# A change to a kernel

A Trainium2 kernel in raw Bass. Each change is traced through the code before it is run; then its result is given, and at the end why.

## The inputs

From the reference program:

~~~python
D_MODEL = 1024
BATCH = 1
SEQ = 256
DEPTH = 2
CHUNK = 64
Q_BLOCK = 128
PLE_DIM = 256
MLA_HEADS = 16
MLA_Q_LORA = D_MODEL // 2
MLA_KV_LORA = D_MODEL // 4
MLA_NOPE = 128
MLA_ROPE = 64
MLA_V = 128
ROPE_THETA = 10000.0
GLA_HEADS = 4
GLA_QK = D_MODEL // 2
GLA_VD = D_MODEL
GLA_DK = GLA_QK // GLA_HEADS
GLA_DV = GLA_VD // GLA_HEADS
GLA_GATE_RANK = 16
GLA_TAU = 16.0
D_FF = 2816
CONV_W = 3
N_MLA = (DEPTH + 1) // 2
N_GLA = DEPTH // 2
DN_ALPHA = (2 * DEPTH) ** 0.25
DN_BETA = (8 * DEPTH) ** -0.25
EPS = 1e-5
NEG_INF = -1e30
N_META = 16
N_A = DEPTH // 2
N_B = DEPTH - N_A
N_HEADS = 8
HEAD_DIM = D_MODEL // N_HEADS
CONV_WIDTH = 3
BLOCK = 128
PAD = (-N_META) % BLOCK
LN_EPS = 1e-5
DEEPNORM_ALPHA = (2 * DEPTH) ** 0.25
DEEPNORM_BETA = (8 * DEPTH) ** -0.25
NEG_INF_2 = -1e30
_drawn_inputs = setup_inputs
def setup_inputs(seed=0):
    out = dict(first_inputs(seed))
    for name, value in second_inputs(seed + 1).items():
        if name != "x":
            out[name + "_2"] = value
    return out
def setup_inputs(seed=0):
    import zlib
    import numpy as np
    out = dict(_drawn_inputs(seed))
    spreads = {}
    factors = {'mla_q_norm': 8.0,
     'mla_kv_norm': 8.0,
     'mla_w_uk': 2.784,
     'gla_b_a': 5.992,
     'gla_o_norm': 33.534,
     'ln1_g': 3.667,
     'ln1_b': 3.928,
     'ln2_g': 3.893,
     'ln2_b': 3.982,
     'ffn_conv_b': 8.0,
     'ple_b_gate': 54.844,
     'f_bias_2': 60.552}
    for name, (base, spread) in spreads.items():
        noise = np.random.default_rng([zlib.crc32(name.encode()), seed]).standard_normal(out[name].shape)
        drawn = base * np.exp(spread * noise) if base else spread * noise
        out[name] = __import__('jax').numpy.asarray(drawn.astype(out[name].dtype))
    for name, factor in factors.items():
        out[name] = (out[name] * factor).astype(out[name].dtype)
    return out
~~~

## The kernel

This version passes the check below. Parts that the changes do not touch are left out, as marked.

~~~python
from contextlib import ExitStack
import numpy as np
import concourse.bass as bass
from concourse import mybir
F32 = mybir.dt.float32
F32R = mybir.dt.float32r
I32 = mybir.dt.int32
ALU = mybir.AluOpType
ACT = mybir.ActivationFunctionType
AX_X = mybir.AxisListType.X
P = 128
D = 1024
KD = D // P
SEQ = 256
META = 16
T = META + SEQ
TOK = slice(META, T)
# ... lines 18 to 71 left out
VECS = [("q_norm", 4), ("kv_norm", 2), ("o_norm", 8), ("ln_g", 10 * 8), ("ln_b", 10 * 8),
# ... lines 73 to 96 left out
def build(nc, stream, xT, metaT, pT, pos, params, consts, causal, wa2, out):
    ctx = ExitStack()
    with ctx:
        def sb(name, shape, dt=F32):
            return ctx.enter_context(nc.sbuf_tensor(name, shape, dt))
        def sem(name):
            return ctx.enter_context(nc.semaphore(name))
# ... lines 104 to 119 left out
        acc1 = sb("acc1", [P, T])
# ... lines 121 to 128 left out
        ps = ctx.enter_context(nc.psum_tensor("ps", [P, 8, 512], F32))
# ... lines 130 to 140 left out
        def pcol(name, i=0):
            return par[:, COL[name] + i:COL[name] + i + 1]
# ... lines 143 to 200 left out
        row_mean = cols[:, 20:23]
# ... lines 202 to 217 left out
        dve_step = sem("dve_step")
# ... lines 219 to 223 left out
        mean_ready = sem("mean_ready")
        rstd_ready = sem("rstd_ready")
        mean_spread = sem("mean_spread")
# ... lines 227 to 230 left out
        normed = sem("normed")
        x_ready = sem("x_ready")
# ... lines 233 to 244 left out
        c_split = sem("c_split")
        kr_swapped = sem("kr_swapped")
        kr_ready = sem("kr_ready")
        q_copied = sem("q_copied")
        qr_copied = sem("qr_copied")
        qr_swapped = sem("qr_swapped")
        qr_ready = sem("qr_ready")
        k_copied = sem("k_copied")
        v_copied = sem("v_copied")
        scores = sem("scores")
        maxed = sem("maxed")
        exped = sem("exped")
        probs = sem("probs")
        turned = sem("turned")
        turned_sb = sem("turned_sb")
        mixed = sem("mixed")
        part_ready = sem("part_ready")
        gate_tap = sem("gate_tap")
        gate_conv = sem("gate_conv")
        gated = sem("gated")
        up_tap = sem("up_tap")
        h_ready = sem("h_ready")
        p_hi = sem("p_hi")
        p_split = sem("p_split")
        pp_copied = sem("pp_copied")
        sig_ready = sem("sig_ready")
        px_ready = sem("px_ready")
        aT_ready = sem("aT_ready")
        z_ready = sem("z_ready")
        ln_ready = sem("ln_ready")
        la_ready = sem("la_ready")
        suf_ready = sem("suf_ready")
        tot_ready = sem("tot_ready")
        ed_ready = sem("ed_ready")
        dec_ready = sem("dec_ready")
        gk_copied = sem("gk_copied")
        gv_copied = sem("gv_copied")
        gq_copied = sem("gq_copied")
        gr_ready = sem("gr_ready")
        kdec_ready = sem("kdec_ready")
        upd_ready = sem("upd_ready")
        state_ready = sem("state_ready")
        go_ready = sem("go_ready")
        go_bn = sem("go_bn")
        go_var = sem("go_var")
        go_std = sem("go_std")
        go_normed = sem("go_normed")
        go_turned = sem("go_turned")
        go_h = sem("go_h")
# ... lines 294 to 299 stand in the diff
        vT_copied = sem("vT_copied")
        vt_turned = sem("vt_turned")
        vs_copied = sem("vs_copied")
        f_logit = sem("f_logit")
        f_ln = sem("f_ln")
        c_ready = sem("c_ready")
        v_zeroed = sem("v_zeroed")
        q_spread = sem("q_spread")
        mask_ready = sem("mask_ready")
        cq_ready = sem("cq_ready")
        cq_copied = sem("cq_copied")
        aq_copied = sem("aq_copied")
        cols_of = {name: slice(0, T) if name in ("ffn2", "conv", "ffn3") else TOK for name in LN}
        pooled_of = {name: 6 if name == "gla" else 7 for name in LN}
        def each_unit(phase, body, n=None, first=0):
            n = n or dict(PHASES)[phase]
            base = BASE[phase] + first
            for i in range(n):
                body(base + i, (base + i) % BANKS, i, i // 2, i % BANKS)
        block = ctx.enter_context(nc.Block())
        @block.sync
        def _(sp):
            def load(u):
                sp.dma_start(raw[:, u % SLOTS, :], stream[SOURCE[u]:SOURCE[u] + 1, :, :].rearrange("a p n -> p (a n)")
                             ).then_inc(w_landed[u % SLOTS], 16)
            def load_x(half):
                k = slice(4 * half, 4 * half + 4)
                rows = slice(4 * half * P, (4 * half + 4) * P)
                sp.dma_start(x[:, k, TOK], xT[rows, :].rearrange("(k p) t -> p k t", p=P)).then_inc((in_x, in_x_end)[half], 16)
            load_x(0)
            load(0)
            load_x(1)
            load(1)
            load(2)
            load(3)
            sp.dma_start(posi, pos.partition_broadcast(P).rearrange("q a t -> q (a t)")).then_inc(in_pos, 16)
            sp.dma_start(con[:, :], consts).then_inc(in_con, 16)
            load(4)
            for b in range(2):
                sp.dma_start(icol[:, b:b + 1], pos[0, b * P:(b + 1) * P].rearrange("(p a) -> p a", a=1)).then_inc(in_pos, 16)
            for u in range(5, SLOTS):
                load(u)
            sp.dma_start(x[:, :, 0:META], metaT.rearrange("(k p) t -> p k t", p=P)).then_inc(in_meta, 16)
            sp.dma_start(par[:, :], params).then_inc(in_par, 16)
            for u in range(SLOTS, UNITS):
# ... lines 345 to 351 stand in the diff
        def _(act):
            def hi(u):
                if u < UNITS:
                    act.wait_ge(w_landed[u % SLOTS], 16 * (u // SLOTS + 1))
                    nc.scalar.activation(w_hi[:, u % SLOTS, :], raw[:, u % SLOTS, :], ACT.Copy).then_inc(w_hi_ready, 1)
            def hi_next(u):
                hi(u + AHEAD)
            steps = [0]
            def link(ins):
                steps[0] += 1
                ins.then_inc(act_step, 1)
                act.wait_ge(act_step, steps[0])
            def squares(k, tiles, cols):
                for n in tiles:
                    act.wait_ge(y_ready, KD * k + n + 1)
                    nc.scalar.activation(sq[:, n, cols], y[:, n, cols], ACT.Square).then_inc(sq_ready, 1)
            cell = [0]
            def spare(func):
                at = cell[0]
                cell[0] += 1
                nc.scalar.activation(idle[0:1, at:at + 1], ones1[0:1, 0:1], func)
            def warm(func):
                spare(func)
            def layer_norm(k, cw, after=None):
                blocks, rows = len(token_blocks(cw)), token_blocks(cw)[0][1]
                act.wait_ge(var_ready, k + 1)
# ... lines 378 to 384 stand in the diff
                                             bias=pcol("ln_b", KD * k + n)).then_inc(x_ready, 1)
                    if k < 9:
                        nc.scalar.activation(a_hi[:, n, cw], y[:, n, cw], ACT.Identity, scale=pcol("ln_g", KD * k + n),
                                             bias=pcol("ln_b", KD * k + n)).then_inc(x_hi_ready, 1)
            def exponentials(a, w0, w1, sm):
                at = 4 * (a % 2)
                act.wait_ge(maxed, a + 1)
                for b, part in ((0, slice(0, w0)), (1, slice(w0, w0 + w1))):
                    nc.scalar.activation(sm[:, sm_at(a), part], sm[:, sm_at(a), part], ACT.Exp,
                                         bias=cols[:, at + b:at + b + 1],
                                         accum_out=cols[:, at + 2 + b:at + 3 + b]).then_inc(exped, 1)
            def ffn(f):
                cw = ffn_cols(f)
                n_cols = cw.stop - cw.start
                conv = f in CONV_FFNS
                def up(u, slot, i, j, r):
                    jb = r // 2
                    if conv:
                        act.wait_ge(unit_done, u + 1)
                        tap, done = ((f_tg, gate_tap), (f_tu, up_tap))[r % 2]
                        nc.scalar.activation(tap[:, jb, 0:n_cols], ps[:, slot, 0:n_cols], ACT.Identity,
                                             scale=par[:, bass.ds(COL["conv_w"] + (3 * f + 2) * 2 * NF + i, 1)],
                                             bias=par[:, bass.ds(COL["conv_b"] + f * 2 * NF + i, 1)]).then_inc(done, 1)
                        hi_next(u)
                        if r % 2 == 0:
                            act.wait_ge(gate_conv, f * NF + j + 1)
                            nc.scalar.activation(f_act[:, jb, 0:n_cols], f_tg[:, jb, 0:n_cols],
                                                 ACT.Gelu_apprx_tanh).then_inc(gated, 1)
                    else:
                        hi_next(u)
                        if r % 2 == 0:
                            act.wait_ge(unit_done, u + 1)
                            nc.scalar.activation(f_act[:, jb, 0:n_cols], ps[:, slot, 0:n_cols], ACT.Silu).then_inc(gated, 1)
                    if r % 2 == 1:
                        act.wait_ge(h_ready, f * NF + j + 1)
                        nc.scalar.activation(h_hi[:, bass.ds(j, 1), cw], f_h[:, jb:jb + 1, 0:n_cols],
                                             ACT.Copy).then_inc(h_hi_ready, 1)
                def down(u, slot, i, j, r):
                    hi_next(u)
                warm(ACT.Gelu_apprx_tanh if conv else ACT.Silu)
                each_unit(f"up{f}", up)
                warm(ACT.Sqrt)
                if conv:
                    split_p(f)
                k = LN[f"ffn{f}"]
                last = BASE[f"down{f}"] + 21
                each_unit(f"down{f}", down, 10)
                squares(k, range(4), cw)
                hi_next(BASE[f"down{f}"] + 10)
                each_unit(f"down{f}", down, 10, 11)
# ... lines 435 to 443 left out
            def projected(l, i):
                u = BASE[f"proj{l}"] + i
                act.wait_ge(unit_done, u + 1)
                for b in range(2):
                    two = pp[:, 4 * i + 2 * b:4 * i + 2 * b + 2, :].rearrange("p a b -> p (a b)")
                    nc.scalar.activation(two, ps[:, 4 + b, :], ACT.Copy).then_inc(pp_copied, 1)
            def embedding(l):
                warm(ACT.Sigmoid)
                u = BASE[f"gate{l}"]
                for n in range(KD):
                    slot = (u + n) % BANKS
                    act.wait_ge(unit_done, u + n + 1)
                    nc.scalar.activation(f_act[:, n % 2, 0:SEQ], ps[:, slot, 0:SEQ], ACT.Sigmoid,
                                         bias=pcol("ple_b", KD * l + n)).then_inc(sig_ready, 1)
                    for m in ([n - 1] if 0 < n < KD - 1 else [n - 1, n] if n else []):
                        act.wait_ge(px_ready, KD * l + m + 1)
                        nc.scalar.activation(b_hi[:, m, TOK], x[:, m, TOK], ACT.Copy).then_inc(x_hi_ready, 1)
# ... lines 461 to 463 left out
            def split_p(l):
                act.wait_ge(in_p, 16 * (l + 1))
                for n in range(2):
                    nc.scalar.activation(b_hi[:, n, TOK], p_raw[:, n, :], ACT.Copy).then_inc(p_hi, 1)
# ... lines 468 to 475 left out
            warm(ACT.Copy)
            act.wait_ge(in_x, 16)
            for n in range(4):
                nc.scalar.activation(a_hi[:, n, TOK], x[:, n, TOK], ACT.Copy).then_inc(x_hi_ready, 1)
            hi(0)
            act.wait_ge(in_x_end, 16)
            for n in range(4, KD):
                nc.scalar.activation(a_hi[:, n, TOK], x[:, n, TOK], ACT.Copy).then_inc(x_hi_ready, 1)
# ... lines 484 to 486 left out
            for n in range(7):
                act.wait_ge(unit_done, u + n + 1)
                if n < 6:
                    nc.scalar.activation(c_raw[:, n, :], ps[:, (u + n) % BANKS, 0:SEQ], ACT.Copy).then_inc(c_copied, 1)
                    nc.scalar.activation(c_sq[:, n, :], ps[:, (u + n) % BANKS, 0:SEQ], ACT.Square).then_inc(c_copied, 1)
                else:
                    nc.scalar.activation(kr_raw, ps[:, (u + n) % BANKS, 0:SEQ], ACT.Copy).then_inc(c_copied, 1)
# ... lines 494 to 502 left out
            for n in range(6):
                act.wait_ge(c_normed, n + 1)
                nc.scalar.activation(b_hi[:, n, TOK], c_raw[:, n, :], ACT.Copy).then_inc(c_hi, 1)
            hi_next(u + 6)
            def two_tiles(dst, i, bank):
                return nc.scalar.activation(dst[:, 2 * i:2 * i + 2, :].rearrange("p a b -> p (a b)"), ps[:, bank, :], ACT.Copy)
# ... lines 509 to 518 left out
            def mla_value(u, i, banks):
                act.wait_ge(unit_done, u + 1)
                for m in range(2):
                    nc.scalar.activation(vm[:, m, 512 * i:512 * i + 512], ps[:, banks[m], :], ACT.Copy).then_inc(v_copied, 1)
            warm(ACT.Exp)
            act.wait_ge(in_meta, 16)
            nc.scalar.activation(b_hi[:, :, 0:META], x[:, :, 0:META], ACT.Copy).then_inc(meta_split, 1)
# ... lines 526 to 544 left out
            for i in range(18):
# ... lines 546 to 560 left out
                if i < 16:
# ... lines 562 to 564 left out
                    nc.scalar.activation(pt_m[:, i % 2, :], ps[:, 6, 0:384], ACT.Copy).then_inc(turned_sb, 1)
                if 1 <= i <= 16:
                    act.wait_ge(mixed, i)
                    nc.scalar.activation(h_hi[:, i - 1, TOK], ps[:, 7, 0:SEQ], ACT.Copy).then_inc(h_hi_ready, 1)
# ... lines 569 to 587 left out
            for m in range(2):
                nc.scalar.activation(g_k[:, m, :], ps[:, m, :], ACT.Copy).then_inc(gk_copied, 1)
# ... lines 590 to 599 left out
            for m in range(2):
                nc.scalar.activation(g_v[:, m, 0:512], ps[:, 2 + m, :], ACT.Copy).then_inc(gv_copied, 1)
# ... lines 602 to 610 left out
            for m in range(2):
                nc.scalar.activation(g_v[:, m, 512:1024], ps[:, m, :], ACT.Copy).then_inc(gv_copied, 1)
            for i in range(4):
                u = BASE["gla_q"] + i
                act.wait_ge(unit_done, u + 1)
                nc.scalar.activation(g_q[:, i, :], ps[:, (u + 2) % BANKS, 0:SEQ], ACT.Copy, scale=GLA_SCALE).then_inc(gq_copied, 1)
                hi_next(u)
            def gate_r(n):
                act.wait_ge(unit_done, BASE["gla_r"] + n + 1)
                nc.scalar.activation(g_rs[:, n, :], ps[:, n % 2, 0:SEQ],
                                     ACT.Copy if n in (3, 4) else ACT.Silu).then_inc(gr_ready, 1)
# ... lines 622 to 624 left out
            def gla_high(t):
                act.wait_ge(go_h, t + 1)
                nc.scalar.activation(h_hi[:, t, TOK], g_h[:, t, :], ACT.Copy).then_inc(h_hi_ready, 1)
# ... lines 628 to 659 left out
            for i in range(24):
                u, n = BASE["conv_in"] + i, i // 3
                act.wait_ge(unit_done, u + 1)
                if i % 3 == 0:
                    nc.scalar.activation(f_tg[:, n % 2, :], ps[:, u % BANKS, 0:T], ACT.Copy).then_inc(cg_copied, 1)
                hi_next(u)
                if i % 3 == 2:
                    act.wait_ge(hc_ready, n + 1)
                    nc.scalar.activation(h_hi[:, n, :], f_h[:, n % 2, :], ACT.Copy).then_inc(h_hi_ready, 1)
# ... lines 669 to 672 left out
            for n in range(8):
                u = BASE["kv_k"] + n
                act.wait_ge(unit_done, u + 1)
                nc.scalar.activation(k_sh[:, n, :], ps[:, u % BANKS, 0:T], ACT.Copy).then_inc(ks_copied, 1)
                hi_next(u)
            for n in range(8):
# ... lines 679 to 682 left out
                nc.scalar.activation(vT[:, n % 2, :], ps[:, u % BANKS, 0:T], ACT.Copy).then_inc(vT_copied, 1)
# ... lines 684 to 686 left out
            nc.scalar.activation(f_z[0:8, :], ps[0:8, u % BANKS, 0:T], ACT.Identity, bias=pcol("f_bias")[0:8, :]).then_inc(f_logit, 1)
            link(nc.scalar.activation(f_t[0:8, :], ps[0:8, u % BANKS, 0:T], ACT.Abs, bias=pcol("f_bias")[0:8, :]))
# ... lines 689 to 695 left out
            def query(n):
                u = BASE["att_q"] + n
                act.wait_ge(unit_done, u + 1)
                nc.scalar.activation(a_q[:, n, :], ps[:, ATT_Q_BANK[n], 0:SEQ], ACT.Copy, scale=ATT_SCALE).then_inc(aq_copied, 1)
                if n < 7:
                    hi_next(u)
            def att_mixed(t):
                a = 16 + t
                act.wait_ge(mixed, a + 1)
                nc.scalar.activation(h_hi[:, t, TOK], ps[:, 2 + a % 2, 0:SEQ], ACT.Copy).then_inc(h_hi_ready, 1)
            for n in range(3):
                query(n)
            for i in range(-2, 9):
# ... lines 709 to 715 left out
                if 3 <= i:
                    att_mixed(i - 1)
                if 0 <= i < 8:
                    act.wait_ge(turned, a + 1)
                    if i >= 2:
                        act.wait_ge(mixed, a - 1)
                    nc.scalar.activation(pt_a[:, a % 2, :], ps[:, 6 + a % 2, 0:384], ACT.Copy).then_inc(turned_sb, 1)
                    nc.scalar.activation(ptm_a[:, a % 2, :], ps[:, 2 + a % 2, SEQ:512], ACT.Copy).then_inc(turned_sb, 1)
                if 1 <= i < 3:
                    att_mixed(i - 1)
                if 3 <= i < 6:
                    hi_next(BASE["att_o"] + i - 3)
            warm(ACT.Sqrt)
            squares(LN["att"], range(5), TOK)
            u = BASE["att_o"]
            hi_next(u + 3)
            squares(LN["att"], [5], TOK)
            hi_next(u + 4)
            hi_next(u + 5)
            squares(LN["att"], [6], TOK)
            hi_next(u + 6)
            squares(LN["att"], [7], TOK)
            hi_next(u + 7)
            layer_norm(LN["att"], TOK)
            ffn(5)
            layer_norm(LN["ffn5"], TOK)
        @block.gpsimd
        def _(pool):
            steps = [0]
            def sums(k, tiles, cw):
                for n in range(1, tiles):
                    pool.wait_ge(y_ready, KD * k + n + 1)
                    pool.wait_ge(sq_ready, KD * k + n + 1)
                    last = n == tiles - 1
                    for acc, src in ((acc1, y), (acc2, sq)):
                        first = src[:, 0, cw] if n == 1 else acc[:, cw]
                        ins = nc.gpsimd.tensor_tensor(acc[:, cw], first, src[:, n, cw], ALU.add)
                        ins.then_inc(sums_ready if last else pool_step, 1)
                    if not last:
                        steps[0] += 2
                        pool.wait_ge(pool_step, steps[0])
            for acc, first, last in ((acc1, 0, 4), (acc2, 4, 6)):
                for n in range(first + 1, last):
                    pool.wait_ge(c_copied, 2 * n + 2)
                    before = c_sq[:, first, :] if n == first + 1 else acc[:, TOK]
                    ins = nc.gpsimd.tensor_tensor(acc[:, TOK], before, c_sq[:, n, :], ALU.add)
                    ins.then_inc(c_pooled if n == last - 1 else pool_step, 1)
                    if n < last - 1:
                        steps[0] += 1
# ... lines 765 to 770 stand in the diff
                if u < UNITS:
                    dve.wait_ge(w_hi_ready, u + 1)
                    nc.vector.tensor_tensor(w_lo[:, u % SLOTS, :], raw[:, u % SLOTS, :], w_hi[:, u % SLOTS, :].bitcast(F32),
                                            ALU.subtract).then_inc(w_lo_ready, 1)
            def lo_next(u):
                lo(u + AHEAD)
            steps = [0]
            def link(*ins):
                steps[0] += 1
                ins[-1].then_inc(dve_step, 1)
                dve.wait_ge(dve_step, steps[0])
            def residual(k, n, bank, cw):
                nc.vector.scalar_tensor_tensor(y[:, n, cw], x[:, n, cw], ALPHA, ps[:, bank, 0:cw.stop - cw.start],
                                               ALU.mult, ALU.add).then_inc(y_ready, 1)
            def layer_norm(k, cw, split, covered=False):
                n_cols = cw.stop - cw.start
                blocks, rows = len(token_blocks(cw)), token_blocks(cw)[0][1]
                mean, spread = row_mean[0:rows, 0:blocks], row_var[0:rows, 0:blocks]
                def summed(bank, base):
                    return ps[0:rows, bank, base:base + blocks * P].rearrange("p (b w) -> p b w", w=P)[:, :, 0]
                dve.wait_ge(stats_ready, k + 1)
                nc.vector.tensor_scalar(mean, summed(6, 0), 1.0 / D, None, ALU.mult).then_inc(mean_ready, 1)
                dve.wait_ge(mean_ready, k + 1)
                link(nc.vector.tensor_tensor(spread, mean, mean, ALU.mult))
                link(nc.vector.scalar_tensor_tensor(spread, summed(*sum_place(cw)), 1.0 / D, spread, ALU.mult, ALU.subtract))
                nc.vector.tensor_scalar(spread, spread, 0.0, EPS, ALU.max, ALU.add).then_inc(var_ready, 1)
                def less_mean(n):
                    steps[0] += 1
                    nc.vector.tensor_tensor(y[:, n, cw], y[:, n, cw], ps[:, 7, 0:n_cols], ALU.subtract).then_inc(dve_step, 1)
                    return steps[0]
                lessened = []
                if not covered:
                    dve.wait_ge(mean_spread, k + 1)
                    lessened.append(less_mean(0))
                dve.wait_ge(std_ready, k + 1)
                nc.vector.reciprocal(spread, spread).then_inc(rstd_ready, 1)
                dve.wait_ge(mean_spread, k + 1)
                for n in range(len(lessened), 3):
# ... lines 809 to 815 stand in the diff
                    dve.wait_ge(normed, KD * k + 1)
                    steps[0] += 1
                    made = steps[0]
                    nc.vector.tensor_scalar(x[:, 0, cw], y[:, 0, cw], pcol("ln_g", KD * k), pcol("ln_b", KD * k),
                                            ALU.mult, ALU.add).then_inc(dve_step, 1)
                scaled(1)
                for n in range(KD):
                    if k < 9:
                        dve.wait_ge(x_hi_ready, X_SPLIT[split] + n + 1)
                        if n == 0:
# ... lines 826 to 835 stand in the diff
                dve.wait_ge(scores, a + 1)
                held = 2 if mla else 3
                if t >= held:
                    dve.wait_ge(turned, a - held + 1)
                if mla:
                    link(nc.vector.scalar_tensor_tensor(sm[:, sm_at(a), :], ps[:, bank, 0:w0 + w1], MLA_SCALE, mask,
                                                        ALU.mult, ALU.add))
                else:
                    nc.vector.scalar_tensor_tensor(sm[:, sm_at(a), 0:w0], ps[:, bank, 0:w0],
                                                   cq_col[:, 0, t:t + 1], mask[:, t, 0:w0], ALU.add, ALU.add)
                    link(nc.vector.scalar_tensor_tensor(sm[:, sm_at(a), w0:w0 + w1], ps[:, bank, w0:w0 + w1],
                                                        cq_col[:, 1, t:t + 1], mask[:, t, w0:w0 + w1],
                                                        ALU.add, ALU.add))
                nc.vector.tensor_reduce(cols[:, at:at + 1], sm[:, sm_at(a), 0:w0], AX_X, ALU.max, negate=True)
                nc.vector.tensor_reduce(cols[:, at + 1:at + 2], sm[:, sm_at(a), w0:w0 + w1], AX_X, ALU.max,
                                        negate=True).then_inc(maxed, 1)
            def normalized(a, w0, w1, sm):
                at = 4 * (a % 2)
                dve.wait_ge(exped, 2 * a + 2)
                link(nc.vector.reciprocal(cols[:, 8 + at:10 + at], cols[:, at + 2:at + 4]))
                nc.vector.tensor_scalar(sm[:, sm_at(a), 0:w0], sm[:, sm_at(a), 0:w0], cols[:, 8 + at:9 + at], None, ALU.mult)
                nc.vector.tensor_scalar(sm[:, sm_at(a), w0:w0 + w1], sm[:, sm_at(a), w0:w0 + w1],
                                        cols[:, 9 + at:10 + at], None, ALU.mult).then_inc(probs, 1)
            def mixed_low(a, h_count, n, bank):
                dve.wait_ge(h_hi_ready, h_count)
                nc.vector.tensor_tensor(h_lo[:, n, TOK], ps[:, bank, 0:SEQ], h_hi[:, n, TOK].bitcast(F32),
                                        ALU.subtract).then_inc(h_split, 1)
            def ffn(f):
                cw = ffn_cols(f)
                n_cols = cw.stop - cw.start
                conv = f in CONV_FFNS
                base = H_SPLIT[f"ffn{f}"]
                def taps(t, jb, slot, i, dve_count):
                    w = COL["conv_w"] + 3 * f * 2 * NF
                    nc.vector.scalar_tensor_tensor(t[:, jb, 1:SEQ], ps[:, slot, 0:SEQ - 1],
                                                   par[:, bass.ds(w + 2 * NF + i, 1)], t[:, jb, 1:SEQ],
                                                   ALU.mult, ALU.add).then_inc(tapped, 1)
                    dve.wait_ge(tapped, dve_count)
                    return nc.vector.scalar_tensor_tensor(t[:, jb, 2:SEQ], ps[:, slot, 0:SEQ - 2],
                                                          par[:, bass.ds(w + i, 1)], t[:, jb, 2:SEQ], ALU.mult, ALU.add)
                def up(u, slot, i, j, r):
                    jb = r // 2
                    if r % 2 == 0:
                        if conv:
                            dve.wait_ge(gate_tap, f * NF + j + 1)
                            taps(f_tg, jb, slot, i, f * 2 * NF + i + 1).then_inc(gate_conv, 1)
                        else:
                            dve.wait_ge(gated, f * NF + j + 1)
                        lo_next(u)
# ... lines 885 to 898 left out
                    nc.vector.tensor_tensor(h_lo[:, bass.ds(j, 1), cw], f_h[:, jb:jb + 1, 0:n_cols],
                                            h_hi[:, bass.ds(j, 1), cw].bitcast(F32), ALU.subtract).then_inc(h_split, 1)
# ... lines 901 to 940 left out
            def head_mask(t):
                dve.wait_ge(q_spread, t + 1)
                nc.vector.tensor_tensor(mask_c[:, t, 0:144], ps[:, 4 + t % 4, 0:144], mask_a[:, 0:144], ALU.add)
                nc.vector.tensor_tensor(mask_c[:, t, 144:416], ps[:, 4 + t % 4, 0:T], mask_a[:, 144:416], ALU.add).then_inc(mask_ready, 1)
            def embedding(l):
# ... lines 946 to 948 left out
                for n in range(KD):
                    dve.wait_ge(sig_ready, KD * l + n + 1)
                    link(nc.vector.tensor_tensor(f_act[:, n % 2, 0:SEQ], f_act[:, n % 2, 0:SEQ], pp[:, n, :], ALU.mult))
                    nc.vector.tensor_tensor(x[:, n, TOK], x[:, n, TOK], f_act[:, n % 2, 0:SEQ], ALU.add).then_inc(px_ready, 1)
                    if n < KD - 1:
                        lo_next(u + n)
                    for m in ([n - 1] if 0 < n < KD - 1 else [n - 1, n] if n else []):
                        dve.wait_ge(x_hi_ready, X_SPLIT[f"ple{l}"] + m + 1)
                        nc.vector.tensor_tensor(b_lo[:, m, TOK], x[:, m, TOK], b_hi[:, m, TOK].bitcast(F32),
                                                ALU.subtract).then_inc(x_split, 1)
# ... lines 959 to 965 left out
            def split_p(l):
                for n in range(2):
                    dve.wait_ge(p_hi, 2 * l + n + 1)
                    nc.vector.tensor_tensor(b_lo[:, n, TOK], p_raw[:, n, :], b_hi[:, n, TOK].bitcast(F32),
                                            ALU.subtract).then_inc(p_split, 1)
# ... lines 971 to 982 left out
            for n in range(KD):
# ... lines 984 to 986 left out
                nc.vector.tensor_tensor(a_lo[:, n, TOK], x[:, n, TOK], a_hi[:, n, TOK].bitcast(F32),
                                        ALU.subtract).then_inc(x_split, 1)
# ... lines 989 to 996 left out
            link(nc.vector.tensor_scalar(rope_a, cosT, float(1 / TWO_PI), MAGIC, ALU.mult, ALU.add))
            link(nc.vector.tensor_scalar(rope_a, rope_a, -MAGIC, None, ALU.add))
            for part in (6.28125, 1.93500518798828125e-3, float(TWO_PI - 6.28125 - 1.93500518798828125e-3)):
                link(nc.vector.scalar_tensor_tensor(cosT, rope_a, -part, cosT, ALU.mult, ALU.add))
            link(nc.vector.tensor_scalar(sinT, cosT, 3.1415925, -3.1415925, ALU.min, ALU.max))
            link(nc.vector.tensor_scalar(rope_b, cosT, float(np.pi / 2), float(TWO_PI), ALU.is_gt, ALU.mult))
            link(nc.vector.scalar_tensor_tensor(cosT, cosT, float(np.pi / 2), rope_b, ALU.add, ALU.subtract))
# ... lines 1004 to 1018 left out
            nc.vector.tensor_scalar(row_c[:, 0:2], c_summed[:, 0:2], 1.0 / 512, EPS, ALU.mult, ALU.add).then_inc(c_var, 1)
            nc.vector.tensor_scalar(row_c[:, 2:4], c_summed[:, 2:4], 1.0 / 256, EPS, ALU.mult, ALU.add).then_inc(c_var, 1)
# ... lines 1021 to 1024 left out
            for n in range(7):
                if n < 6:
                    g = pcol("q_norm", n) if n < 4 else pcol("kv_norm", n - 4)
                    nc.vector.scalar_tensor_tensor(c_raw[:, n, :], c_raw[:, n, :], g, ps[:, 6, SEQ * (n // 4):SEQ * (n // 4 + 1)],
                                                   ALU.mult, ALU.mult).then_inc(c_normed, 1)
                if n > 0:
                    dve.wait_ge(c_hi, n)
                    nc.vector.tensor_tensor(b_lo[:, n - 1, TOK], c_raw[:, n - 1, :], b_hi[:, n - 1, TOK].bitcast(F32),
                                            ALU.subtract).then_inc(c_split, 1)
# ... lines 1034 to 1040 left out
            nc.vector.tensor_tensor(krm[0:64, 0, :], kr_raw[0:64, :], qr_t[0:64, 0, :], ALU.add).then_inc(kr_ready, 1)
            nc.vector.tensor_tensor(krm[64:P, 1, :], kr_raw[64:P, :], qr_t[64:P, 0, :], ALU.add).then_inc(kr_ready, 1)
            def rope(half, i, bank):
                dve.wait_ge(qr_swapped, 2 * half + i + 1)
                for n in (2 * i, 2 * i + 1):
# ... lines 1046 to 1048 left out
                    nc.vector.tensor_tensor(qr[:, n, :], qr[:, n, :], qr_t[:, n, :], ALU.add).then_inc(qr_ready, 1)
# ... lines 1050 to 1061 left out
            nc.vector.tensor_tensor(b_lo[:, :, 0:META], x[:, :, 0:META], b_hi[:, :, 0:META].bitcast(F32),
                                    ALU.subtract).then_inc(meta_lo, 1)
# ... lines 1064 to 1068 left out
            for i in range(18):
# ... lines 1070 to 1076 left out
                if i >= 10:
                    n = i - 10
                    dve.wait_ge(unit_done, BASE["mla_oa"] + n + 1)
                    nc.vector.scalar_tensor_tensor(y[:, n, TOK], x[:, n, TOK], ALPHA, ps[:, MLA_O_BANK[n % 4], 0:SEQ],
                                                   ALU.mult, ALU.add).then_inc(part_ready, 1)
# ... lines 1082 to 1088 left out
            for i in range(8):
                dve.wait_ge(unit_done, u + i + 1)
                dve.wait_ge(part_ready, i + 1)
                nc.vector.tensor_tensor(y[:, i, TOK], y[:, i, TOK], ps[:, MLA_O_BANK[i % 4], 0:SEQ], ALU.add).then_inc(y_ready, 1)
# ... lines 1093 to 1101 left out
            for m in range(2):
                nc.vector.scalar_tensor_tensor(g_la[:, m, :], ps[:, 6 + m, :], 0.0, g_t[:, m, :],
                                               ALU.min, ALU.subtract).then_inc(la_ready, 1)
# ... lines 1105 to 1109 left out
            def state(c):
# ... lines 1111 to 1113 left out
                for hd in range(4):
# ... lines 1115 to 1117 left out
                    else:
# ... lines 1119 to 1122 left out
                        ins = nc.vector.scalar_tensor_tensor(g_S[c % 2][:, hd, :], g_S[(c - 1) % 2][:, hd, :],
                                                             g_dec[:, hd, c:c + 1], u_ps, ALU.mult, ALU.add)
# ... lines 1125 to 1131 left out
            def head_var(m):
# ... lines 1133 to 1136 left out
                nc.vector.tensor_scalar(g_rstd[:, m, :], g_mv[:, 4 * m:4 * m + 4, 1], EPS, None, ALU.add).then_inc(go_var, 1)
            def head_norm(m):
                dve.wait_ge(go_std, m + 1)
                link(nc.vector.reciprocal(g_rstd[:, m, :], g_rstd[:, m, :]))
                for hd in range(4):
                    nc.vector.tensor_scalar(g_on[:, m, hd * 256:(hd + 1) * 256], o_ps(m, hd), g_mv[:, 4 * m + hd, 0:1],
                                            g_rstd[:, m, hd:hd + 1], ALU.subtract, ALU.mult).then_inc(go_normed, 1)
            def head_gate(m, t):
# ... lines 1145 to 1147 left out
                return nc.vector.scalar_tensor_tensor(g_h[:, t, rows], ps[:, (6, 4)[m] + t // 4, (t % 4) * P:(t % 4 + 1) * P],
                                                      pcol("o_norm", t), g_rs[:, t, rows], ALU.mult, ALU.mult)
            def gla_low(t):
                dve.wait_ge(h_hi_ready, H_SPLIT["gla"] + t + 1)
                nc.vector.tensor_tensor(h_lo[:, t, TOK], g_h[:, t, :], h_hi[:, t, TOK].bitcast(F32),
                                        ALU.subtract).then_inc(h_split, 1)
# ... lines 1154 to 1193 left out
            for n in range(8):
# ... lines 1195 to 1201 left out
                link(nc.vector.tensor_scalar(f_tu[:, nb, :], f_tg[:, nb, :], pcol("sconv_w", 16 + n), None, ALU.mult))
                link(nc.vector.scalar_tensor_tensor(f_tu[:, nb, 1:T], f_tg[:, nb, 0:T - 1], pcol("sconv_w", 8 + n),
                                                    f_tu[:, nb, 1:T], ALU.mult, ALU.add))
                link(nc.vector.scalar_tensor_tensor(f_tu[:, nb, 2:T], f_tg[:, nb, 0:T - 2], pcol("sconv_w", n),
                                                    f_tu[:, nb, 2:T], ALU.mult, ALU.add))
# ... lines 1207 to 1210 left out
                nc.vector.tensor_tensor(h_lo[:, n, :], f_h[:, nb, :], h_hi[:, n, :].bitcast(F32),
                                        ALU.subtract).then_inc(h_split, 1)
# ... lines 1213 to 1230 left out
            link(nc.vector.scalar_tensor_tensor(f_z[0:8, :], f_z[0:8, :], 0.0, f_t[0:8, :], ALU.min, ALU.subtract))
            link(nc.vector.tensor_tensor_scan(cum_c[0:8, :], f_one[0:8, :], f_z[0:8, :], 0.0, ALU.mult, ALU.add))
# ... lines 1233 to 1249 left out
            for i in range(4):
                dve.wait_ge(unit_done, u + 2 * (i // 2) + 2)
                nc.vector.scalar_tensor_tensor(y[:, i, TOK], x[:, i, TOK], ALPHA, ps[:, i // 2, (i % 2) * SEQ:(i % 2 + 1) * SEQ],
                                               ALU.mult, ALU.add).then_inc(y_ready, 1)
# ... lines 1254 to 1262 left out
        def _(pe):
# ... lines 1264 to 1281 left out
                base = BASE[phase]
                pe.wait_ge(w_lo_ready, base + n_units)
                for k in range(KD):
                    pe.wait_ge(high, count + k + 1)
                    for u in range(base, base + n_units):
                        dst, (wh, wl) = ps[:, u % BANKS, 0:cw.stop - cw.start], tile(u, k)
                        nc.tensor.matmul(dst, wh, src_hi[:, k, cw], start=k == 0, stop=False, skip_group_check=True)
                        nc.tensor.matmul(dst, wl, src_hi[:, k, cw], start=False, stop=False, skip_group_check=True)
                    pe.wait_ge(split, count + k + 1)
                    for u in range(base, base + n_units):
                        dst, (wh, wl) = ps[:, u % BANKS, 0:cw.stop - cw.start], tile(u, k)
                        ins = nc.tensor.matmul(dst, wh, src_lo[:, k, cw], start=False, stop=k == KD - 1, skip_group_check=True)
                        if k == KD - 1:
                            ins.then_inc(unit_done, 1)
            def stream_product(phase, cw, src_hi, src_lo, x_stage, n_units=3):
                opening(phase, cw, src_hi, src_lo, x_hi_ready, x_split, X_SPLIT[x_stage], n_units)
                each_unit(phase, whole(cw, src_hi, src_lo), dict(PHASES)[phase] - n_units, n_units)
            def sums(k, cw, pooled):
                blocks = token_blocks(cw)
                rows = blocks[0][1]
                n_ones = P // 2 if rows < P else P
                def column(which, src, first=False, last=False):
                    bank, base = ((6, 0), sum_place(cw))[which]
                    for j, (at, _) in enumerate(blocks):
                        ins = nc.tensor.matmul(ps[0:rows, bank, base + j * P:base + j * P + n_ones], src[:, at:at + rows], ones[:, 0:n_ones],
                                               start=first and j == 0, stop=last, skip_group_check=True)
                    return ins
                def pooled_squares():
                    pe.wait_ge(sums_ready, 2 * k + 2)
                    column(1, acc2, sum_place(cw)[0] != 6)
                pe.wait_ge(sums_ready, 2 * k + 1)
                column(0, acc1, True)
                for n in range(pooled, KD):
                    pe.wait_ge(y_ready, KD * k + n + 1)
                    column(0, y[:, n, :], False, n == KD - 1)
                    if n == KD - 1:
                        pooled_squares()
                    pe.wait_ge(sq_ready, KD * k + n + 1)
                    ins = column(1, sq[:, n, :], False, n == KD - 1)
                ins.then_inc(stats_ready, 1)
            def spread(k, cw, bank, row, ready, done):
                blocks = token_blocks(cw)
                rows = blocks[0][1]
                pe.wait_ge(ready, k + 1)
                for j, (at, _) in enumerate(blocks):
                    ins = nc.tensor.transpose(ps[:, bank, at - cw.start:at - cw.start + rows],
                                              row[0:rows, j:j + 1].to_broadcast([rows, P]), ident[0:rows, 0:rows])
                ins.then_inc(done, 1)
            def stats(k, cw, pooled):
                sums(k, cw, pooled)
                keep_busy(1)
                spread(k, cw, 7, row_mean, mean_ready, mean_spread)
                keep_busy(3)
                spread(k, cw, 6, row_var, rstd_ready, rstd_spread)
                keep_busy(6)
            def spread_c(t):
                pe.wait_ge(c_ready, 1)
                if t >= 4:
                    pe.wait_ge(mask_ready, t - 3)
                nc.tensor.matmul(ps[:, 4 + t % 4, 0:T], ident[:, t:t + 1].to_broadcast([P, P]), neg_c,
                                 start=True, stop=True, skip_group_check=True).then_inc(q_spread, 1)
            def turn_c():
                pe.wait_ge(mask_ready, 8)
                for b in range(2):
                    ins = nc.tensor.matmul(ps[:, 4, 8 * b:8 * b + 8], cum_c[0:8, META + b * P:META + (b + 1) * P], ident[0:8, 0:8],
                                           start=True, stop=True, skip_group_check=True)
                ins.then_inc(cq_ready, 1)
            def ffn(f, src_hi, src_lo, x_stage, n_units=3):
                cw = ffn_cols(f)
                n_cols = cw.stop - cw.start
                base = H_SPLIT[f"ffn{f}"]
                opening(f"up{f}", cw, src_hi, src_lo, x_hi_ready, x_split, X_SPLIT[x_stage], n_units)
                for i in range(n_units, 2 * NF):
                    u = BASE[f"up{f}"] + i
                    whole(cw, src_hi, src_lo)(u, u % BANKS, i, i // 2, i % BANKS)
                    if f == 4 and 8 <= i < 16:
                        spread_c(i - 8)
                    if f == 4 and i == 16:
                        turn_c()
                if f == 4:
                    pe.wait_ge(cq_copied, 1)
                for half in range(2):
                    bank = 4 * (1 - half)
                    def down(u, slot, i, j, r):
                        pe.wait_ge(w_lo_ready, u + 1)
                        if half == 0:
                            pe.wait_ge(h_split, base + 2 * i + 4)
                        for kk in range(2):
                            k = bass.ds(2 * i + 2 + kk, 1)
                            for q in range(4):
                                ins = three(ps[:, bank + q:bank + q + 1, 0:n_cols], *tile(u, 4 * kk + q),
                                            h_hi[:, k, cw], h_lo[:, k, cw], False, False)
                        ins.then_inc(unit_done, 1)
                    u = BASE[f"down{f}"] + 11 * half
                    pe.wait_ge(w_lo_ready, u + 1)
                    pe.wait_ge(h_split, base + (2 if half == 0 else NF))
                    for kk in range(2):
                        for q in range(4):
                            ins = three(ps[:, bank + q, 0:n_cols], *tile(u, 4 * kk + q), h_hi[:, kk, cw],
                                        h_lo[:, kk, cw], kk == 0, False)
                    ins.then_inc(unit_done, 1)
                    closing = (1, 2 if f in CONV_FFNS else 3)[half]
                    each_unit(f"down{f}", down, 10 - closing, 11 * half + 1)
                    u += 11 - closing
# ... lines 1386 to 1432 left out
            for at, acc in ((0, acc1), (2, acc2)):
# ... lines 1434 to 1633 left out
            spread(LN["ffn0"], TOK, 7, row_mean, mean_ready, mean_spread)
            spread(LN["ffn0"], TOK, 6, row_var, rstd_ready, rstd_spread)
# ... lines 1636 to 1735 left out
            spread(LN["ffn1"], TOK, 7, row_mean, mean_ready, mean_spread)
            spread(LN["ffn1"], TOK, 6, row_var, rstd_ready, rstd_spread)
# ... lines 1738 to 1971 left out
~~~

## The check

Each version is built for the chip and then run in the instruction-level simulator with its race detector on. The run must end, and the outputs must be finite and agree with the reference within bounds. A version can fail by a data race, a semaphore race, a deadlock, NaN or inf, wrong values, a read of memory that it has not written, or a refusal by the build. The simulator fills memory that was never written with NaN and refuses most reads of bytes that still belong to an earlier tile.

## Change 1, to the kernel above

~~~diff
--- before.py
+++ after.py
@@ -294,6 +294,9 @@
         tapped = sem("tapped")
         up_conv = sem("up_conv")
         meta_lo = sem("meta_lo")
+        last_mean = sem("last_mean")
+        last_less = sem("last_less")
+        last_x = sem("last_x")
         cg_copied = sem("cg_copied")
         hc_ready = sem("hc_ready")
         ks_copied = sem("ks_copied")
@@ -345,7 +348,10 @@
                 sp.wait_ge(unit_done, u - SLOTS + 1)
                 load(u)
             for n in range(KD):
-                sp.wait_ge(x_ready, 9 * (KD - 1) + n + 1)
+                if n < 6:
+                    sp.wait_ge(x_ready, 9 * (KD - 1) + n + 1)
+                else:
+                    sp.wait_ge(last_x, n - 5)
                 sp.dma_start(out[n * P:(n + 1) * P, :], x[:, n, TOK]).then_inc(out_done, 16)
             sp.wait_ge(out_done, 16 * KD)
         @block.scalar
@@ -378,7 +384,10 @@
                 nc.scalar.activation(row_var[0:rows, 0:blocks], row_var[0:rows, 0:blocks], ACT.Sqrt).then_inc(std_ready, 1)
                 if after is not None:
                     hi_next(after)
-                for n in range(KD):
+                if k == 9:
+                    act.wait_ge(mean_spread, k + 1)
+                    nc.scalar.activation(acc1[:, cw], ps[:, 7, 0:SEQ], ACT.Copy).then_inc(last_mean, 1)
+                for n in range(KD if k < 9 else 6):
                     act.wait_ge(normed, KD * k + n + 1)
                     if k == 9 or n >= 1:
                         nc.scalar.activation(x[:, n, cw], y[:, n, cw], ACT.Identity, scale=pcol("ln_g", KD * k + n),
@@ -765,6 +774,9 @@
                         pool.wait_ge(pool_step, steps[0])
             for name, k in LN.items():
                 sums(k, pooled_of[name], cols_of[name])
+            pool.wait_ge(last_mean, 1)
+            for n in range(4, KD):
+                nc.gpsimd.tensor_tensor(y[:, n, TOK], y[:, n, TOK], acc1[:, TOK], ALU.subtract).then_inc(last_less, 1)
         @block.vector
         def _(dve):
             def lo(u):
@@ -809,7 +821,10 @@
                     lessened.append(less_mean(n))
                 dve.wait_ge(rstd_spread, k + 1)
                 def scaled(n):
-                    dve.wait_ge(dve_step, lessened[n])
+                    if k == 9 and n >= 4:
+                        dve.wait_ge(last_less, n - 3)
+                    else:
+                        dve.wait_ge(dve_step, lessened[n])
                     nc.vector.tensor_tensor(y[:, n, cw], y[:, n, cw], ps[:, 6, 0:n_cols], ALU.mult).then_inc(normed, 1)
                 scaled(0)
                 if k < 9:
@@ -826,10 +841,15 @@
                             dve.wait_ge(dve_step, made)
                         nc.vector.tensor_tensor(a_lo[:, n, cw], x[:, n, cw], a_hi[:, n, cw].bitcast(F32),
                                                 ALU.subtract).then_inc(x_split, 1)
-                    if n + 3 < KD:
+                    if n + 3 < (KD if k < 9 else 4):
                         lessened.append(less_mean(n + 3))
                     if n + 2 < KD:
                         scaled(n + 2)
+                if k == 9:
+                    for n in (6, 7):
+                        dve.wait_ge(normed, KD * k + n + 1)
+                        nc.vector.tensor_scalar(x[:, n, cw], y[:, n, cw], pcol("ln_g", KD * k + n), pcol("ln_b", KD * k + n),
+                                                ALU.mult, ALU.add).then_inc(last_x, 1)
             def masked(t, first, w0, w1, sm, mask, mla):
                 a = first + t
                 at, bank = 4 * (a % 2), 4 + a % 2
~~~

### Trace

1. The hunks in order.
- New semaphores `last_mean`, `last_less`, `last_x`.
- Sync: output rows n = 6, 7 wait on `last_x` at 1 and 2. Rows 0 to 5 keep `x_ready` at 64 to 69.
- ScalarE `layer_norm`, k = 9: a wait for `mean_spread` at 10, a Copy of `ps[:, 7, 0:SEQ]` (bank 7) into `acc1[:, TOK]`, and a final loop cut to n = 0..5.
- GpSimd, after all sums: a wait on `last_mean`, then `y[:, n, TOK]` minus `acc1` for n = 4..7, incrementing `last_less`.
- VectorE `scaled`: for k = 9 and n ≥ 4 it waits on `last_less` at n - 3 instead of a `dve_step` value.
- VectorE loop: for k = 9 the mean subtraction stops after n = 3, and x tiles 6 and 7 are written on VectorE, incrementing `last_x`.

2. Do the output counts still match? For k < 9, ScalarE increments `x_ready` for n = 1..7, which is 7 each and 63 over nine norms. At k = 9 it now adds n = 0..5, ending at 69. Sync waits for 63 + n + 1, so 64 for n = 0 and 69 for n = 5. Tiles 6 and 7 wait for `last_x` at 1 and 2, and the only increments are the two VectorE instructions, issued in that order. The counts agree.

3. Does `lessened` still cover every index it is asked for? If `covered` is false, entry 0 is made early and the range adds 1 and 2. If it is true, the range adds 0, 1 and 2. Either way the list has three entries before the loop. At n = 0, 3 < 4 adds entry 3, and `scaled(2)` follows. At n = 1, 4 < 4 is false and `scaled(3)` uses entry 3. At n = 2, `scaled(4)` takes the new branch and waits for `last_less` at 1. At n = 5, `scaled(7)` waits for 4. No missing index is read.

4. Can the new waits form a cycle? ScalarE needs `mean_spread` 10, which TensorE gives after `mean_ready`. VectorE gives `mean_ready` before any of the new waits. ScalarE then copies and increments `last_mean` before its first `normed` wait. GpSimd has finished `sums(9, ...)`, since TensorE needed `sums_ready` for these statistics. Its four subtractions need nothing from the VectorE loop. VectorE's `scaled(4)` therefore always gets its increment, and the tail's `normed` waits at 79 and 80 follow `scaled(6)` and `scaled(7)`. No cycle is present.

5. Is `acc1` free when ScalarE overwrites it? GpSimd writes it in `sums(9)`. TensorE reads it in `column(0, acc1, True)`, after `sums_ready`. That matmul precedes the transpose carrying `mean_spread`, and the Trainium skill's page on TensorE states that matmuls start and complete in program order. ScalarE's wait therefore covers both the old writer and the old reader. GpSimd reads the new bytes after `last_mean` is 1. All of `acc1[:, TOK]` is 256 columns, as is the copied source.

6. Are the `y` tiles 4..7 free for GpSimd to rewrite? Their writer is VectorE's residual, and their readers are ScalarE's squares, TensorE's column sums and GpSimd's own sums. GpSimd's sum loop stops at n = 6, so it never waits directly for y[7]. Yet `last_mean` follows ScalarE's wait on `mean_spread`, which follows TensorE's wait for `y_ready` on n = 7 and its reading matmuls. VectorE touches y[4..7] only after `last_less`. Both GpSimd operands and the output are in SBUF, and each instruction writes a separate tile. This part is ordered.

7. Are x tiles 6 and 7 ordered? VectorE waits for `normed` at 79 and 80, its own multiplications, then reads y and writes x. ScalarE no longer writes these tiles at k = 9. The older x values were read by VectorE's residual of ffn5, before the statistics. Sync reads after `last_x`. The `normed` wait also satisfies the same-engine dependence.

8. What else is using bank 7 while ScalarE copies it? The reader already there is `less_mean`: `nc.vector.tensor_tensor(y[:, n, cw], y[:, n, cw], ps[:, 7, 0:n_cols], ALU.subtract)`. The new reader is `nc.scalar.activation(acc1[:, cw], ps[:, 7, 0:SEQ], ACT.Copy)`. Both take 128 partitions and columns 0..255, so all four quadrants of one bank are shared.

9. Does any line order the two readers? ScalarE increments `std_ready` on its Sqrt, passes `mean_spread` 10 and issues the Copy. VectorE passes `std_ready` 10, runs the reciprocal, passes the same `mean_spread` 10 and issues `less_mean` for tiles up to 2. Tile 3 follows `scaled(1)`. The uncovered branch may issue tile 0 even earlier. No VectorE wait names `last_mean` before these reads. The first use of its consequence is `scaled(4)`, through `last_less`, after all four `less_mean` calls. ScalarE waits for no `dve_step` value before the Copy. They are unordered and released by nearly the same events.

10. Does a pair of reads matter? For ordinary bytes it would not, since neither changes the bank. The Trainium skill's PSUM page says otherwise for banks: two engines in one bank and quadrant at once raise `PSUM_COLLISION`, ScalarE read with VectorE read included, and the readers mostly get wrong data. In the version before, bank 7's mean was read by VectorE alone here.

11. Could TensorE add to it? The later spread goes to bank 6, so its transposes do not touch bank 7. The body of `keep_busy` is left out, so its bank is not judged.

12. Weighing: counts, indices, the reuse of `acc1`, and the handoffs of y and x all close. The remaining fault is the unordered ScalarE and VectorE access to bank 7, reached before any output is stored. Whether the checker counts two reads as a conflict is the remaining uncertainty; if it does not, nothing else found would stop a pass. The forecast is a PSUM bank conflict reported as a data race.

Verdict before the run: it fails with a data race (chance of passing: 45 in 100).

### Result

The version failed with a data race.

~~~text
PsumBankConflict: PSUM bank conflict (core 0): Activation READ(ps) and the earlier DVE READ(ps) both use PSUM bank 7, partitions 0-31, and nothing orders them: the earlier instruction is DVE instruction #1819 and engine Activation is only synchronized with DVE instructions through #1818.
Prior Instruction I-7981 : DVE TensorTensor wait:S[mean_spread]>=10 out=[dt.float32@y_set+16:[[2176, 128], [1, 256]]] in=[dt.float32@y_set+16:[[2176, 128], [1, 256]], dt.float32@ps_set+3584:[[4096, 128], [1, 256]]] op=AluOpType.subtract  update:S[dve_step]++1
Current Instruction I-3977 : ACT Activation wait:S[mean_spread]>=10 out=[dt.float32@acc1_set+16:[[272, 128], [1, 256]]] in=[dt.float32@ps_set+3584:[[4096, 128], [1, 256]], 0, 1, 0] func=ActivationFunctionType.Copy  update:S[last_mean]++1
~~~

## Trying a fix

Steps 8 and 9 found this: Activation I-3977 is the new Copy, DVE I-7981 (#1819, `y_set+16`, tile 0) is `less_mean(0)`, and both wait only for `mean_spread` 10. At `k == 9`, `less_mean` must wait for `last_mean`; placed inside it, the wait covers every call.

~~~diff
--- before.py
+++ after.py
@@ -808,4 +808,6 @@
                 nc.vector.tensor_scalar(spread, spread, 0.0, EPS, ALU.max, ALU.add).then_inc(var_ready, 1)
                 def less_mean(n):
+                    if k == 9:
+                        dve.wait_ge(last_mean, 1)
                     steps[0] += 1
                     nc.vector.tensor_tensor(y[:, n, cw], y[:, n, cw], ps[:, 7, 0:n_cols], ALU.subtract).then_inc(dve_step, 1)
~~~

Every VectorE read of bank 7 in the last norm now follows the completed Copy. The Copy needs only `mean_spread` 10, whose chain ends at `mean_ready`, and the Sqrt needs `var_ready`; VectorE gives both before `less_mean`, so no cycle arises. The single `last_mean` increment serves repeated waits, and no other count moves. A later fault in the `y` or `x` handoffs, or in the left-out `keep_busy`, could still show, though their printed orders close. Chance of passing: 88 in 100.

The patched version passed the check.

The run confirms that ordering the Copy before `less_mean` removes the bank conflict and that nothing else fails the check; the patched version was not run on a chip. The patch cures the fault, giving up the overlap of Copy with `less_mean`; only the first `last_mean` wait is needed. The forecast's "Every VectorE read of bank 7" guesses at the left-out `sum_place`; a variance read there would precede the Copy through `var_ready`.

## Why change 1 failed

The deciding rule, from the Trainium skill's PSUM page, applies to banks and quadrants, not bytes: engines must be kept apart even when neither writes. Before the change VectorE was the sole reader of the spread mean in bank 7 in the last norm, and `mean_spread` ordered it after TensorE's write. On a chip, overlapping reads would go wrong: the page reports the error on 20 of 20 executes for this pairing, with mostly wrong data. This kernel on a chip is not run.

The trace in hindsight. The forecast was right. Steps 8 to 10 decided it, and they hold. The remark in step 9 that the uncovered branch "may issue tile 0 even earlier" fits the instruction the message names.

The recounts hold: `x_ready` reaches 63 and then 69, `lessened` has four entries at k = 9, and `last_less` reaches 4. The pass of the patched version agrees with them.

The failing run settles the doubt in step 12: the checker does count two reads as a bank conflict. Step 11 rightly left `keep_busy` unjudged because its body is left out.

To carry over. When a change makes a second engine read or write a PSUM bank that another engine also uses, check that semaphores order the two accesses or that they use different banks or quadrants; two reads count too, and so do different columns of one bank. Sharing the producer's semaphore orders each reader after the producer, but not the readers against each other.
